# A change to a kernel

A Trainium2 kernel in raw Bass. Each change is traced through the code before it is run; then its result is given, and at the end why.

## The inputs

From the reference program:

~~~python
D_MODEL = 1024
BATCH = 1
SEQ = 256
DEPTH = 1
GRID_W = 64
CTX_LEN = 256
NA_HEAD_DIM = 64
N_NA_HEADS = (D_MODEL // 2) // NA_HEAD_DIM
NA_WIDTH = N_NA_HEADS * NA_HEAD_DIM
NA_WIN_H = 8
NA_WIN_W = 16
NA_QBLOCK_W = 16
NA_KSPAN_W = NA_QBLOCK_W + NA_WIN_W
ROPE_BASE = 10000.0
HG_DK = 128
HG_DV = 128
N_HG_HEADS = (D_MODEL // 2) // HG_DV
HG_KEY_WIDTH = N_HG_HEADS * HG_DK
HG_WIDTH = N_HG_HEADS * HG_DV
HG_CHUNK = 32
MIX_WIDTH = NA_WIDTH + HG_WIDTH
IN_COLS = 3 * NA_WIDTH + 3 * HG_KEY_WIDTH + 2 * HG_WIDTH
N_EXPERTS = 16
EC_CAPACITY_FACTOR = 2
D_EXPERT = ((8 * D_MODEL // 3 + 63) // 64) * 64
RMS_EPS = 1e-6
DEPTH_2 = 2
EPS = 1e-6
A_HEADS = 4
A_HEAD_DIM = 128
A_WIDTH = A_HEADS * A_HEAD_DIM
SHORT_CONV_W = 5
DELTA_CHUNK = 64
B_Q_HEADS = 8
B_KV_HEADS = 2
B_HEAD_DIM = 64
B_GROUP = B_Q_HEADS // B_KV_HEADS
B_WIDTH = B_Q_HEADS * B_HEAD_DIM
B_KV_WIDTH = B_KV_HEADS * B_HEAD_DIM
ROPE_AXIS_PAIRS = B_HEAD_DIM // 4
ROPE_THETA = 10000.0
Q_BLOCK = 128
def setup_inputs(seed=0):
    out = dict(first_inputs(seed))
    for name, value in second_inputs(seed + 1).items():
        if name != "x":
            out[name + "_2"] = value
    return out
def setup_inputs(seed=0):
    import zlib
    import numpy as np
    out = dict(_drawn_inputs(seed))
    spreads = {}
    factors = {'g_post2': 3.549,
     'na_rpb': 2.743,
     'g_mix_post_2': 3.069,
     'g_ffn_post_2': 3.176,
     'hyb_out_norm_2': 3.691,
     'hyb_q_norm_2': 8.0,
     'hyb_k_norm_2': 8.0,
     'conf_b_in_2': 8.0,
     'conf_dw_b_2': 6.138,
     'conf_ln_g_2': 3.679,
     'conf_ln_b_2': 22.199,
     'conf_b_out_2': 6.683}
    for name, (base, spread) in spreads.items():
        noise = np.random.default_rng([zlib.crc32(name.encode()), seed]).standard_normal(out[name].shape)
        drawn = base * np.exp(spread * noise) if base else spread * noise
        out[name] = jnp.asarray(drawn.astype(out[name].dtype))
    for name, factor in factors.items():
        out[name] = (out[name] * factor).astype(out[name].dtype)
    return out
~~~

## The kernel

This version passes the check below. Parts that the changes do not touch are left out, as marked.

~~~python
import numpy as np
import concourse.bass as bass
from concourse import mybir
from contextlib import ExitStack
LAST_STAGE = 99
F32 = mybir.dt.float32
U32 = mybir.dt.uint32
ALU = mybir.AluOpType
ACT = mybir.ActivationFunctionType
AX = mybir.AxisListType
P = 128
D = 1024
KT = D // P
SEQ = 256
TT = SEQ // P
HALF = 512
# ... lines 17 to 33 left out
N_LEVELS = 6
# ... lines 35 to 37 left out
def constants():
# ... lines 39 to 54 left out
    for k in range(N_LEVELS):
        w = 1 << k
        m = (a // (2 * w) == b // (2 * w)) & (a // w % 2 == 1) & (b // w % 2 == 0)
        parts[f"level{k}_0"] = m
        parts[f"level{k}_1"] = m.T
    tok = np.arange(SEQ)
    freq = (10000.0 ** (-np.arange(16, dtype=np.float32) / 16)).astype(np.float32)
    rows = (tok // 64).astype(np.float32)[:, None] * freq
    cols = (tok % 64).astype(np.float32)[:, None] * freq
    cos = np.concatenate([np.cos(rows)] * 2 + [np.cos(cols)] * 2, 1)
    sin = np.concatenate([-np.sin(rows), np.sin(rows), -np.sin(cols), np.sin(cols)], 1)
# ... lines 66 to 72 left out
    at, places = 0, {}
# ... lines 74 to 84 left out
    at, places = 0, {}
# ... lines 86 to 90 left out
ROW_AT, N_ROWS = places_of(ROWS)
def program(nc, T, out):
    ctx = ExitStack()
    with ctx:
# ... lines 95 to 101 left out
        rows = sb("rows", N_ROWS)
# ... lines 103 to 107 left out
        A = sb("arena", 23552)
# ... lines 109 to 118 left out
        def const(name):
            at, n = CONST_AT[name]
            return consts[:, at:at + n]
# ... lines 122 to 124 left out
        def row(name):
            at, n = ROW_AT[name]
            return rows[:, at:at + n]
        def R(at, n):
            return A[:, at:at + n]
# ... lines 130 to 144 left out
        class Line:
            def __init__(self, eng, own):
                self.eng, self.own, self.n, self.given, self.had = eng, S(own), 0, {}, {}
            def run(self, ins):
                ins.then_inc(self.own, 1)
                self.n += 1
                self.eng.wait_ge(self.own, self.n)
            def give(self, ins, tag):
                ins.then_inc(S(tag), 1)
                self.given[tag] = self.given.get(tag, 0) + 1
                self.eng.wait_ge(S(tag), self.given[tag])
            def need(self, tag, times=1, by=1):
                self.had[tag] = self.had.get(tag, 0) + times
                self.eng.wait_ge(S(tag), self.had[tag] * by)
            def need_load(self, tag, times=1):
                self.need(tag, times, 16)
            def take(self, tag):
                b, n = place[tag]
                self.eng.wait_ge(bank_filled[b], n + 1)
                return psum[:, b, :]
            def filled(self, tag):
                b, n = place[tag]
                self.eng.wait_ge(bank_filled[b], n + 1)
            def ready(self, tag):
                b, n = place[tag]
                self.eng.wait_ge(bank_drained[b], n + 1)
            def drain(self, ins, tag):
                b, n = place[tag]
                ins.then_inc(bank_drained[b], 1)
                self.eng.wait_ge(bank_drained[b], n + 1)
# ... lines 175 to 185 left out
        QL, KL, VL, ZG, QB, BKV = 4096, 5120, 7168, 9216, 10240, 11264
# ... lines 187 to 191 left out
        DL, DT_, DTT, DN, DC = E0, E0 + 1024, E0 + 2048, E0 + 3072, E0 + 4096
        VBG, KBG, UU, WW = E0 + 5120, E0 + 6144, E0 + 7168, E0 + 8192
        KTL, QDD, INT = E0 + 9216, E0 + 10240, E0 + 11264
# ... lines 195 to 200 left out
        def G_STATE(d):
            return R(TMPD if d == 0 else VL + 1024, HALF)
        DELTA_PASSES = [(1, 0), (1, 1), (0, 0), (0, 1)]
        def sm(at, n):
            return small[:, at:at + n]
        @block.tensor
        def _(pe):
# ... lines 208 to 220 left out
            def mm(o, lhsT, rhs, start, stop, done=None, signal=None, frees=None):
# ... lines 222 to 227 left out
                elif signal is not None:
                    m.then_inc(S(signal), 1)
                elif frees is not None:
# ... lines 231 to 233 left out
            def transpose(o, i, done=None):
                m = nc.tensor.transpose(o, i, const("ident")[0:i.shape[0], 0:i.shape[0]])
# ... lines 236 to 245 left out
            def modulation(tag, cname):
# ... lines 247 to 259 left out
                if tag == "mod1":
                    line.need_load("consts_loaded")
                for j in range(4):
                    b = fill((tag, "cols", j))
                    for m in range(12):
                        mm(b[:, 2 * m:2 * m + 2], R(MR + m * P, P)[32 * j:32 * j + 2, :],
                           const("ident")[32 * j:32 * j + 2, 32 * j:32 * j + 2], start=True, stop=True,
                           done=(tag, "cols", j) if m == 11 else None)
                for g in range(2):
                    for h in range(2):
                        j, off = divmod(2 * D + g * 3 * D + h * HALF, MODQ)
                        b = fill((tag, "gate", g, h))
                        mm(b, const("first")[32 * j:32 * j + 2, :], R(MR + off, HALF)[32 * j:32 * j + 2, :],
# ... lines 273 to 345 left out
            modulation("mod1", "c1")
# ... lines 347 to 398 left out
            for d in range(2):
                for t in range(TT):
                    b = fill(("hgc", d, t))
                    whole = (1 - t if d == 0 else t)
                    mm(b, const("after" if d == 0 else "before"), ZC(d, t), True, not whole,
                       done=None if whole else ("hgc", d, t))
                    if whole:
                        mm(b, const("ones"), ZC(d, 1 - t), False, True, done=("hgc", d, t))
            b = fill("decay")
            for d in range(2):
                for t in range(TT):
                    for h in range(HG_HEADS):
                        at = ((d * 2 + t) * 4 + h) * 4
                        mm(b[:, at:at + 4], ZL(d, t)[:, h * P:(h + 1) * P], const("chunk32"), True, True,
# ... lines 413 to 421 left out
            for d in range(2):
                for t in range(TT):
                    for kind in ("pre32", "suf32"):
                        b = fill(("hg", kind, d, t))
                        mm(b, const(f"{kind}_{d}"), ZL(d, t), True, True, done=("hg", kind, d, t))
# ... lines 427 to 495 left out
            for e in range(0, N_EXPERTS, 2):
                b = fill(("posb", e))
                for i in range(2):
                    mm(b[:, i * 256:(i + 1) * 256], const("ident")[0:16, e + i:e + i + 1].to_broadcast([16, P]),
# ... lines 500 to 615 left out
            b = fill("gsums")
            b1 = fill("gsums1")
            for t in range(4):
                for d in range(2):
                    at = t * 8 + d * 4
                    g = sm(64 + at, 4)
                    mm(b[:, at:at + 4], const(f"pre64_{d}"), g, True, True)
                    mm(b[:, 32 + at:36 + at], const(f"suf64_{d}"), g, True, True)
            for n in range(2):
                for t in range(4):
                    o = (b[:, 64 + t * 8:72 + t * 8], b1[:, t * 8:t * 8 + 8])[n]
                    mm(o, const("ones")[64 * n:64 * n + 64, :], sm(64 + t * 8, 8)[64 * n:64 * n + 64, :],
                       True, True, done=("gsums", "gsums1")[n] if t == 3 else None)
            line.need("qk_l2")
            for seg, d in DELTA_PASSES:
                lat = seg == 0
                if d == 0:
                    for t in range(TT):
                        tt = seg * 2 + t
                        transpose4(("kT", seg, t), [R(KL + tt * HALF + h * P, P) for h in range(4)])
                        if lat:
                            transpose4(("qTd", t), [R(QL + t * HALF + h * P, P) for h in range(4)])
                    for t in range(TT):
                        line.ready(("kT", seg, t))
                        if lat:
                            line.ready(("qTd", t))
                for t in range(TT):
                    line.need("gtri")
                    b = fill(("dec", seg, d, t))
                    for h in range(4):
                        mm(b[:, h * P:(h + 1) * P], R(DN + t * HALF + h * P, P), const(f"suf64_{d}"), True, True,
                           done=("dec", seg, d, t) if h == 3 else None)
                    b = fill(("gram", seg, d, t))
                    for h in range(4):
                        kt = R(KTT + t * HALF + h * P, P)
                        mm(b[:, h * P:(h + 1) * P], kt, kt, True, True, done=("gram", seg, d, t) if h == 3 else None)
                if lat:
                    for t in range(TT):
                        line.need("gtri2")
                        b = fill(("decT", d, t))
                        for h in range(4):
                            mm(b[:, h * P:(h + 1) * P], R(DC + t * HALF + h * P, P), const(f"pre64_{d}"), True, True,
                               done=("decT", d, t) if h == 3 else None)
                        b = fill(("kq", d, t))
                        for h in range(4):
                            mm(b[:, h * P:(h + 1) * P], R(KTT + t * HALF + h * P, P), R(QTT + t * HALF + h * P, P),
                               True, True, done=("kq", d, t) if h == 3 else None)
                        line.need("qd_ready")
                        transpose4(("qdT", d, t), [R(DTT + t * HALF + h * P, P) for h in range(4)])
# ... lines 665 to 670 stand in the diff
                            mm(b[:, h * P:(h + 1) * P], R(DC + t * HALF + h * P, P), rhs, True, True,
                               done=("n1", seg, d, lv, t) if h == 3 else None)
                    if lv == 0:
                        continue
                    for t in range(TT):
                        line.ready(("n1", seg, d, lv, t))
                        if lv < N_LEVELS - 1:
                            b = fill(("tct", seg, d, lv, t))
                            for h in range(4):
                                mm(b[:, h * P:(h + 1) * P], R(DN + t * HALF + h * P, P), R(DT_ + t * HALF + h * P, P),
                                   True, True, done=("tct", seg, d, lv, t) if h == 3 else None)
                        b = fill(("tctT", seg, d, lv, t))
# ... lines 683 to 688 stand in the diff
                    b = fill(("u", seg, d, t))
                    for h in range(4):
                        mm(b[:, h * P:(h + 1) * P], R(DTT + t * HALF + h * P, P), R(VBG + t * HALF + h * P, P),
                           True, True, done=("u", seg, d, t) if h == 3 else None)
                    b = fill(("w", seg, d, t))
                    for h in range(4):
                        mm(b[:, h * P:(h + 1) * P], R(KBG + t * HALF + h * P, P), R(DTT + t * HALF + h * P, P),
                           True, True, done=("w", seg, d, t) if h == 3 else None)
                for t in range(TT):
                    line.ready(("u", seg, d, t))
                    line.ready(("w", seg, d, t))
                    if lat:
                        line.ready(("qdT", d, t))
                for i in range(4):
                    t, n = divmod(i if d == 0 else 3 - i, 2)
                    r = slice(64 * n, 64 * n + 64)
                    st = R(SST + i % 2 * HALF, HALF)
                    if i == 0:
                        line.need("d_state")
                    else:
                        line.ready(("dkv", seg, d, i - 1))
                    b = fill(("ws", seg, d, i))
                    for h in range(4):
                        mm(b[r, h * P:(h + 1) * P], R(WW + t * HALF + h * P + 64 * n, 64), st[:, h * P:(h + 1) * P],
                           True, True, done=("ws", seg, d, i) if h == 3 else None)
                    if lat:
                        if d == 0 and n == 0:
                            fill(("dlo", t), bank=6 + t)
                        o = psum[:, 6 + t, :]
                        for h in range(4):
                            mm(o[r, h * P:(h + 1) * P], R(QDD + t * HALF + h * P + 64 * n, 64),
                               st[:, h * P:(h + 1) * P], d == 0 and h == 0, False)
                    line.ready(("ws", seg, d, i))
                    b = fill(("dkv", seg, d, i))
                    for h in range(4):
                        mm(b[:, h * P:(h + 1) * P], R(KTL + t * HALF + h * P, P)[r, :],
                           R(VNW + h * P, P)[r, :], True, True, done=("dkv", seg, d, i) if h == 3 else None)
# ... lines 726 to 754 left out
            for name, at, ready in (("mean", CV, "conf_mean_in"), ("var", SQ, "conf_var_in")):
                line.need(ready)
                b = fill(("conf", name))
                for k in range(KT):
                    mm(b[:, 0:256], const("ones"), R(at + k * 256, 256), start=(k == 0), stop=(k == 7),
# ... lines 760 to 775 left out
        def _(v):
            line = Line(v, "dve_own")
            run, give, need, take, drain = line.run, line.give, line.need, line.take, line.drain
            def bc(a, shape):
                return a.to_broadcast(shape)
# ... lines 781 to 839 left out
            def rope(a, c, s, n_heads, tmp):
# ... lines 841 to 843 left out
                for r in range(2):
                    run(v.tensor_tensor(tv[:, :, :, r, :], av[:, :, :, 1 - r, :],
                                        bc(sv[:, :, r, :].unsqueeze(1), [P, n_heads, 2, 16]), ALU.mult))
                a3 = a.rearrange("p (h e) -> p h e", h=n_heads)
                run(v.tensor_tensor(a3, a3, bc(c.unsqueeze(1), [P, n_heads, HEAD]), ALU.mult))
                return v.tensor_tensor(a, a, tmp, ALU.add)
            def attention(tag, bias, o_tag, outs):
                n = TT * 8
                for i in range(n + 2):
# ... lines 853 to 858 left out
                    if i >= 2:
                        j = i - 2
                        ps = take((tag, "pT", j))
                        if j >= 2:
# ... lines 863 to 865 left out
                            else:
                                line.filled((o_tag, jt))
                        drain(v.tensor_copy(R((WT if bias else WT2) + j % 2 * HALF, HALF), ps), (tag, "pT", j))
                        if j % 8 == 7:
# ... lines 870 to 872 left out
                            drain(v.tensor_tensor(outs[jt].rearrange("p (h e) -> p h e", h=8),
                                                  ps.rearrange("p (h e) -> p h e", h=8),
                                                  bc(sm(616 + jt * 8, 8).unsqueeze(2), [P, 8, HEAD]), ALU.mult),
# ... lines 876 to 887 left out
            line.need_load("rows_loaded")
            line.need_load("mb_loaded", 2)
            modulation("mod1", "g_pre1", "g_pre2", True)
# ... lines 891 to 895 left out
            line.filled(("x1", 1, 1))
# ... lines 897 to 906 left out
            for t in range(TT):
                line.filled(("qT", t))
            for which in range(2):
                for t in range(TT):
                    a = R(PL + which * D + t * HALF, HALF)
                    ins = rope(a, const(f"cos{t}"), const(f"sin{t}"), NA_HEADS, R(WP, HALF))
# ... lines 913 to 954 left out
            for d in range(2):
                for t in range(TT):
# ... lines 957 to 959 left out
                    mask = bc(const(f"pre32_{d}").bitcast(U32).unsqueeze(1), [P, 4, P])
                    drain(v.copy_predicated(am, mask, take(tag).rearrange("p (h c) -> p h c", h=4)), tag)
            line.ready("decay")
            for i in range(7):
                for d in range(2):
# ... lines 965 to 969 left out
                    run(v.tensor_tensor(new.rearrange("p (h e) -> p h e", h=4), old.rearrange("p (h e) -> p h e", h=4),
                                        bc(dec, [P, 4, P]), ALU.mult))
                    drain(v.tensor_tensor(new, new, take(("hgkv", i, d)), ALU.add), ("hgkv", i, d))
            def readout(o_tag, squares, gain, gate_tag, gate, outs):
# ... lines 974 to 977 left out
                for t in range(TT):
                    o3 = outs[t].rearrange("p (h e) -> p h e", h=4)
                    tag = (o_tag, t)
                    drain(v.tensor_tensor(o3, take(tag).rearrange("p (h e) -> p h e", h=4),
                                          bc(sm(724 + 4 * t, 4).unsqueeze(2), [P, 4, P]), ALU.mult), tag)
                    run(v.tensor_tensor(o3, o3, bc(gain.unsqueeze(1), [P, 4, P]), ALU.mult))
# ... lines 984 to 994 left out
                    drain(v.tensor_copy(dst, ps.rearrange("p (k n) -> p k n", k=4)), (tag, "T", t, 0))
# ... lines 996 to 1030 left out
            for t in range(TT):
                give(v.tensor_tensor(R(SEL + t * HALF, HALF).rearrange("p (e s) -> p e s", e=16),
                                     bc(const("iota").unsqueeze(1), [P, 16, CAP]),
                                     bc(sm(48 + t * 16, 16).unsqueeze(2), [P, 16, CAP]), ALU.is_equal), "sel")
            for e in range(0, N_EXPERTS, 2):
                drain(v.tensor_scalar(R(SALL + e * 256, 512), take(("posb", e)), const("slot"), None, ALU.is_equal),
# ... lines 1037 to 1073 left out
            line.filled(("x3", 1, 1))
# ... lines 1075 to 1077 left out
            line.filled(("ctx2", 1, 1))
# ... lines 1079 to 1082 left out
            for ff in range(12):
# ... lines 1084 to 1087 left out
                if ff >= 2:
                    line.filled(("qkvT", ff - 2))
# ... lines 1090 to 1117 left out
            for t in range(TT):
                q = R(QB + t * HALF, HALF)
                q3 = q.rearrange("p (h e) -> p h e", h=8)
                run(v.tensor_tensor(q3, q3, bc(sm(576 + 8 * t, 8).unsqueeze(2), [P, 8, HEAD]), ALU.mult))
                run(v.tensor_tensor(q3, q3, bc(row("q_norm").unsqueeze(1), [P, 8, HEAD]), ALU.mult))
                run(rope(q, const(f"cos{t}"), const(f"sin{t}"), 8, tmp))
                give(v.tensor_scalar(q, q, HEAD ** -0.5, None, ALU.mult), "qb_ready")
            for t in range(4):
                k = R(BKV + t * 272 + 16, P)
                k3 = k.rearrange("p (h e) -> p h e", h=2)
                run(v.tensor_tensor(k3, k3, bc(sm(592 + 2 * t, 2).unsqueeze(2), [P, 2, HEAD]), ALU.mult))
                run(v.tensor_tensor(k3, k3, bc(row("k_norm").unsqueeze(1), [P, 2, HEAD]), ALU.mult))
                if t < 2:
                    run(rope(k, const(f"cos{t}"), const(f"sin{t}"), 2, tmp[:, 0:P]))
                dup = R(KDUP + t * 256, 256).rearrange("p (h r e) -> p h r e", h=2, r=2)
                give(v.tensor_copy(dup, bc(k3.unsqueeze(2), [P, 2, 2, HEAD])), "kb_ready")
# ... lines 1134 to 1136 left out
                return sm(at, 32).rearrange("p (t n) -> p t n", t=4)
            run(v.tensor_tensor(s4(64), x8, bc(row("dt_bias").unsqueeze(1), [P, 4, 8]), ALU.add))
            run(v.tensor_scalar(s4(96), s4(64), -1.0, None, ALU.mult))
            run(v.tensor_tensor(s4(96), s4(96), s4(64), ALU.min))
            give(v.tensor_scalar(s4(64), s4(64), 0.0, None, ALU.max), "soft_in")
            need("soft_exp")
            give(v.tensor_scalar(sm(96, 32), sm(96, 32), 1.0, None, ALU.add), "soft_one")
            need("soft_ln")
            run(v.tensor_tensor(sm(64, 32), sm(64, 32), sm(96, 32), ALU.add))
            run(v.tensor_tensor(s4(64), s4(64), bc(sm(160, 8).unsqueeze(1), [P, 4, 8]), ALU.mult))
            give(v.tensor_scalar(sm(64, 32), sm(64, 32), -1.0, None, ALU.mult), "gb_ready")
            attention("gq", False, "gqo", [R(QB + t * HALF, HALF) for t in range(TT)])
            if LAST_STAGE < 11:
                return
            groups = [R(QL + t * HALF, HALF) for t in range(2)] + [R(KL + t * HALF, HALF) for t in range(4)]
            for i, a in enumerate(groups):
                run(v.tensor_tensor(R(TMPD, HALF), a, a, ALU.mult))
                heads_ss(R(TMPD, HALF), 4, P, 716 + 4 * i)
            rms_scale(24, 1.0, 716, 576)
            run(v.tensor_scalar(sm(576, 8), sm(576, 8), P ** -0.5, None, ALU.mult))
            for i, a in enumerate(groups):
                a3 = a.rearrange("p (h e) -> p h e", h=4)
                ins = v.tensor_tensor(a3, a3, bc(sm(576 + 4 * i, 4).unsqueeze(2), [P, 4, P]), ALU.mult)
                if i < 5:
                    run(ins)
                else:
                    give(ins, "qk_l2")
            line.ready("gsums1")
            for seg, d in DELTA_PASSES:
                lat = seg == 0
                if d == 0:
                    for t in range(TT):
                        drain(v.tensor_copy(R(KTT + t * HALF, HALF), take(("kT", seg, t))), ("kT", seg, t))
                        if lat:
                            drain(v.tensor_copy(R(QTT + t * HALF, HALF), take(("qTd", t))), ("qTd", t))
                def per_head(vec):
                    return bc(vec.unsqueeze(2), [P, 4, P])
                def h3(at):
# ... lines 1175 to 1195 stand in the diff
                    for t in range(TT):
                        at = t * 8 + d * 4
                        give(v.tensor_tensor(h3(DC + t * HALF), bc(const(f"suf64_{d}").unsqueeze(1), [P, 4, P]),
                                             per_head(sm(64 + at, 4)), ALU.mult), "gtri2")
                        line.ready(("decT", d, t))
                        tag = ("kq", d, t)
                        run(v.tensor_tensor(h3(INT + t * HALF), h3(INT + t * HALF),
                                            bc(const(f"pre64_{d}").unsqueeze(1), [P, 4, P]), ALU.mult))
                        drain(v.tensor_tensor(R(INT + t * HALF, HALF), R(INT + t * HALF, HALF), take(tag), ALU.mult), tag)
                        give(v.tensor_tensor(h3(DTT + t * HALF), h3(QL + t * HALF), per_head(sm(256 + at, 4)), ALU.mult),
                             "qd_ready")
                        tag = ("qdT", d, t)
# ... lines 1208 to 1225 stand in the diff
                        ps = take(tb)
                        if lv < N_LEVELS - 1:
                            drain(v.tensor_tensor(R(DT_ + t * HALF, HALF), R(DT_ + t * HALF, HALF), take(ta),
                                                  ALU.subtract), ta)
# ... lines 1230 to 1236 stand in the diff
                    give(v.tensor_copy(R(SST, HALF), G_STATE(d)), "d_state")
                for i in range(4):
                    t, n = divmod(i if d == 0 else 3 - i, 2)
                    r = slice(64 * n, 64 * n + 64)
                    old, new = R(SST + i % 2 * HALF, HALF), R(SST + (1 - i % 2) * HALF, HALF)
                    if lat and i >= 1:
                        if (d, i) == (1, 2):
                            line.filled(("dlo", 1))
                        else:
                            need("o_added")
                    tag = ("ws", seg, d, i)
                    drain(v.tensor_tensor(R(VNW, HALF)[r, :], R(UU + t * HALF, HALF)[r, :], take(tag)[r, :],
                                          ALU.subtract), tag)
                    el = sm(320 + n * 32 + (seg * 2 + t) * 8 + d * 4, 4)
                    run(v.tensor_tensor(new.rearrange("p (h e) -> p h e", h=4), old.rearrange("p (h e) -> p h e", h=4),
                                        per_head(el), ALU.mult))
                    tag = ("dkv", seg, d, i)
                    dst = G_STATE(d) if seg == 1 and i == 3 else new
                    drain(v.tensor_tensor(dst, new, take(tag), ALU.add), tag)
                if lat and d == 0:
                    need("o_added")
            readout("dlo", [R(DL + t * HALF, HALF) for t in range(TT)], row("out_norm"), "z_gate",
                    [R(ZG + t * HALF, HALF) for t in range(TT)],
                    [R(E0 + 1024 + t * HALF, HALF) for t in range(TT)])
            if LAST_STAGE < 12:
                return
            mix_T("out2")
            post(fetch_rows(lambda t, c: ("out2", c, t), YF), YF, ZTF, 0)
            normalise(X, YF)
            modulated_T("f0", 8, 24, 0, XT, 256, 0)
            ffn(0)
            post(fetch_rows(lambda t, c: ("ffd0", t, c), YF), YF, ZTF, 1)
            if LAST_STAGE < 13:
                return
            give(v.memset(R(MB, MODQ), 0.0), "mb_zeroed")
            line.need_load("mb_loaded", 2)
            modulation("mod2_1", "g_mix1", "g_ffn1", False)
# ... lines 1274 to 1309 left out
            give(v.tensor_tensor(cv3, cv3, bc(mu.unsqueeze(1), [P, KT, 256]), ALU.subtract), "centred")
# ... lines 1311 to 1313 left out
            give(v.tensor_tensor(cv3, cv3, bc(r_.unsqueeze(1), [P, KT, 256]), ALU.mult), "ln_in")
# ... lines 1315 to 1321 left out
        def _(a):
# ... lines 1323 to 1345 left out
            def attention(tag, wp):
                for i in range(16):
                    need("row_max")
                    ps = take((tag, i))
                    if i >= 2:
                        line.filled((tag, "pT", i - 2))
# ... lines 1352 to 1359 left out
            def mix_T(tag):
                for t in range(TT):
                    ps = take((tag, "T", t, 1))
                    dst = R(XT + 1024, 1024).rearrange("p (k n) -> p k n", k=4)[:, :, t * P:(t + 1) * P]
                    drain(a.copy(dst, ps.rearrange("p (k n) -> p k n", k=4)), (tag, "T", t, 1))
# ... lines 1365 to 1369 left out
            line.need_load("rows_loaded")
# ... lines 1371 to 1377 left out
            for i, c in enumerate((1, 2, 4, 5, 6)):
                for t in range(2, 4):
                    tag = ("in1", c, t)
                    drain(a.copy(R(PC + i * D + (t - 2) * HALF, HALF), take(tag)), tag)
            if LAST_STAGE < 3:
                return
            for t in range(TT):
                for tag, which in ((("qT", t), 0), (("kcT", t), 1)):
                    dst = R(XT + which * 1024, 1024).rearrange("p (i n) -> p i n", i=4)[:, :, t * P:(t + 1) * P]
                    drain(a.copy(dst, take(tag).rearrange("p (i n) -> p i n", i=4)), tag)
            for t in range(TT):
                for tag, which in ((("qrT", t), 2), (("krT", t), 3)):
                    dst = R(XT + which * 1024, 1024).rearrange("p (i n) -> p i n", i=4)[:, :, t * P:(t + 1) * P]
                    drain(a.copy(dst, take(tag).rearrange("p (i n) -> p i n", i=4)), tag)
# ... lines 1392 to 1424 left out
            for d in range(2):
                for t in range(TT):
                    for which, at in ((0, QDT), (1, KDT)):
                        tag = ("hgT", which, d, t)
                        drain(a.copy(R(at + (2 * d + t) * HALF, HALF), take(tag)), tag)
# ... lines 1430 to 1447 left out
            for e in range(N_EXPERTS):
# ... lines 1449 to 1453 left out
                if e:
                    line.filled(("comb", e - 1, 1, 1))
                for half in range(2):
                    tag = ("y", e, half)
                    drain(a.copy(R(YS + half * HALF, HALF), take(tag)), tag)
# ... lines 1459 to 1469 left out
            for ff in range(13):
                if ff < 12:
# ... lines 1472 to 1474 left out
                    drain(a.copy(dst, take(tag).rearrange("p (s n) -> p s n", s=2)[:, 0:n, :]), tag)
                if ff >= 1:
                    f = ff - 1
                    need("conv_sum")
                    co = R(COUT + f % 2 * HALF, SEQ if f < 4 else HALF)
                    give(a.activation(co, co, ACT.Silu), "conv_done")
                    tag = ("qkvT", f)
                    ps = take(tag)
                    kind, h = divmod(f, 4)
                    base, tiles = ((QL, 2), (KL, 4), (VL, 4))[kind]
                    dst = R(base, tiles * HALF).rearrange("p (t n) -> p t n", t=tiles)[:, :, h * P:(h + 1) * P]
                    drain(a.copy(dst, ps.rearrange("p (t n) -> p t n", t=4)[:, 0:tiles, :]), tag)
            if LAST_STAGE < 10:
                return
            root(sm(576, 24))
            for t in range(TT):
                dst = R(QBT, 1024).rearrange("p (i n) -> p i n", i=4)[:, :, t * P:(t + 1) * P]
                drain(a.copy(dst, take(("qbT", t)).rearrange("p (i n) -> p i n", i=4)), ("qbT", t))
            for g in range(2):
                drain(a.copy(R(KBT + g * HALF, HALF), take(("kbT", g))), ("kbT", g))
            need("soft_in")
            run(a.activation(sm(160, 8), row("a_log"), ACT.Exp))
            give(a.activation(sm(96, 32), sm(96, 32), ACT.Exp), "soft_exp")
            need("soft_one")
            give(a.activation(sm(96, 32), sm(96, 32), ACT.Ln), "soft_ln")
            attention("gq", WP2)
            if LAST_STAGE < 11:
                return
            ba = R(BKV, 4 * 272).rearrange("p (t n) -> p t n", t=4)
            run(a.activation(sm(224, 32).rearrange("p (t n) -> p t n", t=4), ba[:, :, 0:8], ACT.Sigmoid))
            for t in range(TT):
                z = R(ZG + t * HALF, HALF)
                give(a.activation(z, z, ACT.Silu), "z_gate")
            root(sm(576, 24))
            drain(a.activation(sm(256, 96), take("gsums")[:, 0:96], ACT.Exp), "gsums")
            drain(a.activation(sm(352, 32), take("gsums1")[:, 0:32], ACT.Exp), "gsums1")
            for seg, d in DELTA_PASSES:
                for t in range(TT):
                    tag = ("dec", seg, d, t)
                    drain(a.activation(R(DL + t * HALF, HALF), take(tag), ACT.Exp), tag)
                if seg == 0:
# ... lines 1516 to 1521 stand in the diff
            mix_T("out2")
            sum_rows(lambda t: R(YF + t * D, D), JKF, lambda t, c: ("out2", c, t))
            need("x_ready", 2)
            sum_rows(lambda t: X[:, t, :], JKF)
            modulated_T("f0", 8, 24, 0, XT, 256, 0)
            ffn(0)
            sum_rows(lambda t: R(YF + t * D, D), JKF, lambda t, c: ("ffd0", t, c))
            if LAST_STAGE < 13:
                return
            need("x_ready", 2)
            sum_rows(lambda t: X[:, t, :], JKF)
            need("mod_cols")
            modulated_T("x4", 0, 0, 0, XT, 256, 0)
            for f in range(KT // 2):
                if f >= 2:
                    line.ready(("conf", f - 2, 0))
                tag = ("conf", f, 1)
                ps = take(tag)
                for i in range(2):
                    ins = a.activation(R(SGF + f % 2 * 512 + i * 256, 256), ps[:, i * 256:(i + 1) * 256], ACT.Sigmoid,
                                       bias=col("conf_b_in")[:, KT + 2 * f + i:KT + 2 * f + i + 1])
                    if i == 0:
                        run(ins)
                    else:
                        drain(ins, tag)
            need("centred")
            give(a.activation(R(SQ, 2048), R(CV, 2048), ACT.Square), "conf_var_in")
            line.ready(("conf", "var"))
            give(a.activation(R(MU + 256, 256), R(MU + 256, 256), ACT.Sqrt), "root_ready")
            need("ln_in")
            for f in range(KT):
                c = R(CV + f * 256, 256)
                give(a.activation(c, c, ACT.Silu, scale=col("ln_g")[:, f:f + 1], bias=col("ln_b")[:, f:f + 1]), "conf_u")
            sum_rows(lambda t: R(YF + t * D, D), JKF, lambda t, c: ("confo", c, t))
            need("x_ready", 2)
            sum_rows(lambda t: X[:, t, :], JKF)
            modulated_T("f1", 8, 24, 0, XT, 256, 0)
            ffn(1)
            sum_rows(lambda t: R(YF + t * D, D), JKF, lambda t, c: ("ffd1", t, c))
        @block.gpsimd
        def _(g):
            line = Line(g, "pool_own")
            if LAST_STAGE < 3:
                return
            line.need_load("bias_loaded")
            b3 = R(BIAS, 4096).rearrange("p (a k) -> p a k", k=64)
            line.give(g.tensor_tensor(b3, b3, const("window").unsqueeze(1).to_broadcast([P, 64, 64]), ALU.add), "bias_ready")
            if LAST_STAGE < 4:
                return
            for i in range(4):
# ... lines 1572 to 1577 stand in the diff
            def load(dst, src, tag):
                s.dma_start(dst, src).then_inc(S(tag), 16)
            by_order = list(order)
            def weights_in(key, *parts):
                n = order[key]
                if n >= RING:
                    freed, times = freed_by[by_order[n - RING]]
                    s.wait_ge(freed, times)
                for src, view in parts:
                    s.dma_start(view(slot(n % RING)), src).then_inc(slot_loaded[n % RING], 16)
            def mod_in(tag, w, k0, k1):
                for k in range(k0, k1):
                    for h in range(2):
                        src = w[k * P:(k + 1) * P, :].rearrange("p (j h n) -> p j h n", j=4, h=2)[:, :, h, :]
                        weights_in((tag, k, h), (src, lambda s: s.rearrange("p (j n) -> p j n", j=4)))
            def proj_in(tag, w, at, n, key):
                for h in range(2):
                    src = w[h * 512:(h + 1) * 512, at:at + n].rearrange("(k p) n -> p k n", p=P)
                    weights_in((tag, key, h), (src, lambda s: s[:, 0:4 * n].rearrange("p (k n) -> p k n", k=4)))
            def pair_in(tag, w, second, pairs):
                for f in range(pairs):
                    for h in range(2):
                        parts = []
                        for u in range(2):
                            src = w[h * 512:(h + 1) * 512, u * second + f * 256:u * second + (f + 1) * 256]
                            parts.append((src.rearrange("(k p) n -> p k n", p=P),
                                          lambda s, u=u: s[:, 0:2048].rearrange("p (k u n) -> p k u n", k=4, u=2)[:, :, u, :]))
                        weights_in((tag, f, h), *parts)
            def down_in(tag, w):
                for i in range((FT + 2) // 3):
                    n = min(3, FT - 3 * i)
                    src = w[i * 384:i * 384 + n * P, :].rearrange("(k p) n -> p k n", p=P)
                    weights_in((tag, i), (src, lambda s, n=n: s[:, 0:n * D].rearrange("p (k n) -> p k n", k=n)))
            def biases(b):
                line.need("mb_zeroed")
                for i in range(2):
                    load(R(MB, MODQ)[i:P:32, :], b.rearrange("(j n) -> j n", j=4), "mb_loaded")
            def post_rows(a, b):
                load(R(PR, D), a.partition_broadcast(P), "post_rows")
                load(R(PR2, D), b.partition_broadcast(P), "post_rows")
# ... lines 1618 to 1631 stand in the diff
            if LAST_STAGE >= 3:
                line.ready(("mod1", "gate", 1, 1))
                rows_in(R(BIAS, 4096), T["bias"], "bias_loaded")
            if LAST_STAGE >= 2:
                for c in range(3, 8):
                    proj_in("in1", T["w_in"], c * 512, 512, c)
            if LAST_STAGE >= 5:
                for c in range(2):
                    proj_in("out1", T["w_out"], c * 512, 512, c)
            for e in range(N_EXPERTS if LAST_STAGE >= 7 else 0):
                for k in range(KT):
                    for u, name in enumerate(("w_gate", "w_up")):
                        weights_in(("expert", e, u, k), (T[name][e, k * P:(k + 1) * P, :], lambda s: s[:, 0:D_EXPERT]))
                for half in range(2):
                    for j in range(4):
                        blk = T["w_down"][e, j * COLG:(j + 1) * COLG, half * HALF:(half + 1) * HALF]
                        weights_in(("down", e, half, j),
                                   (blk[0:QMAIN * P, :].rearrange("(p q) n -> p q n", q=QMAIN),
                                    lambda s: s.rearrange("p (q n) -> p q n", q=6)[:, 0:QMAIN, :]),
                                   (blk[QMAIN * P:COLG, :],
                                    lambda s: s[0:TAIL].rearrange("p (q n) -> p q n", q=6)[:, QMAIN, :]))
            if LAST_STAGE >= 9:
                mod_in("mod2_0", T["w_mod_2"][0], 0, 2)
                biases(T["b_mod_2"][0])
                line.need("x_ready", 4)
                post_rows(T["g_mix_post"][0], T["g_ffn_post"][0])
                rows_in(R(CX, 2048), T["ctx_2"], "ctx_loaded")
                mod_in("mod2_0", T["w_mod_2"][0], 2, KT)
                for i in range(4):
                    weights_in(("qkv", i), (T["hyb_w"][:, i * 384:(i + 1) * 384].rearrange("(k p) n -> p k n", p=P),
                                            lambda s: s.rearrange("p (k n) -> p k n", k=KT)))
                proj_in("hyb", T["hyb_w"], 1536, 512, "z")
                proj_in("hyb", T["hyb_w"], 2064, 512, "q")
                weights_in(("hyb", "bkv"),
                           (T["hyb_w"][:, 2048:2064].rearrange("(k p) n -> p k n", p=P),
                            lambda s: s[:, 0:2176].rearrange("p (k n) -> p k n", k=KT)[:, :, 0:16]),
                           (T["hyb_w"][:, 2576:2832].rearrange("(k p) n -> p k n", p=P),
                            lambda s: s[:, 0:2176].rearrange("p (k n) -> p k n", k=KT)[:, :, 16:272]))
# ... lines 1670 to 1674 left out
            if LAST_STAGE >= 13:
                mod_in("mod2_1", T["w_mod_2"][1], 0, 2)
                biases(T["b_mod_2"][1])
                post_rows(T["g_mix_post"][1], T["g_ffn_post"][1])
                load(R(E0 + 4096, D), T["conf_b_out"].partition_broadcast(P), "bout_loaded")
                mod_in("mod2_1", T["w_mod_2"][1], 2, KT)
# ... lines 1681 to 1698 left out
    T = {name: nc.dram_tensor(name + "_dram", a.shape, mybir.dt.from_np(a.dtype), kind="ExternalInput").ap()
         for name, a in arrays.items()}
# ... lines 1701 to 1704 left out
def layout(i):
# ... lines 1706 to 1729 left out
    return {
        "cols": np.concatenate([parts[n] for n, _ in COLS], 1),
        "rows": np.concatenate([row_parts[n] for n, _ in ROWS]),
# ... lines 1733 to 1735 left out
        "w_mod": i["w_mod"][0], "b_mod": i["b_mod"][0], "g_post1": i["g_post1"][0], "g_post2": i["g_post2"][0],
# ... lines 1737 to 1743 left out
~~~

## The check

Each version is built for the chip and then run in the instruction-level simulator with its race detector on. The run must end, and the outputs must be finite and agree with the reference within bounds. A version can fail by a data race, a semaphore race, a deadlock, NaN or inf, wrong values, a read of memory that it has not written, or a refusal by the build. The simulator fills memory that was never written with NaN and refuses most reads of bytes that still belong to an earlier tile. The race detector takes semaphore waits and drains, with what follows from them, as order. Queue order serves between TensorE's matmuls and transposes, except in the row-tile case below; on another engine it does not order a compute instruction's write after an earlier compute instruction's read, whatever the distance. It also counts as data races, when nothing orders them, two engines on one PSUM bank and 32-partition quadrant, reads included; two matmuls from different row tiles of one tiling mode into one bank and quadrant; and two Pool instructions in which different Q7 cores both read or both write the same 16 partitions, the cores being counted from each operand's start partition. A wait on an engine's compute instruction covers its earlier compute instructions. Most reads of SBUF or PSUM bytes last written under another tensor's name are refused, padding included.

## Change 1, to the kernel above

~~~diff
--- before.py
+++ after.py
@@ -665,6 +665,8 @@
                 for lv in range(N_LEVELS):
                     for t in range(TT):
                         line.need("c_ready")
+                        if lv:
+                            line.ready(("n1" if lv == 1 else "tctT", seg, d, lv - 1, t))
                         b = fill(("n1", seg, d, lv, t))
                         for h in range(4):
                             rhs = const("ident") if lv == 0 else R(DTT + t * HALF + h * P, P)
@@ -683,6 +685,7 @@
                         for h in range(4):
                             mm(b[:, h * P:(h + 1) * P], R(DT_ + t * HALF + h * P, P), R(DN + t * HALF + h * P, P),
                                True, True, done=("tctT", seg, d, lv, t) if h == 3 else None)
+                line.need("kv_scaled", TT)
                 for t in range(TT):
                     line.ready(("tctT", seg, d, N_LEVELS - 1, t))
                 for t in range(TT):
@@ -1175,21 +1178,13 @@
                     return R(at, HALF).rearrange("p (h e) -> p h e", h=4)
                 for t in range(TT):
                     at = (seg * 2 + t) * 8 + d * 4
-                    g, beta = sm(64 + at, 4), sm(224 + at, 4)
-                    eg, es = sm(256 + at, 4), sm(288 + at, 4)
-                    k3, v3 = h3(KL + (seg * 2 + t) * HALF), h3(VL + (seg * 2 + t) * HALF)
+                    g = sm(64 + at, 4)
                     give(v.tensor_tensor(h3(DN + t * HALF), bc(const(f"pre64_{d}").unsqueeze(1), [P, 4, P]),
                                          per_head(g), ALU.mult), "gtri")
-                    run(v.tensor_tensor(h3(VBG + t * HALF), v3, per_head(beta), ALU.mult))
-                    run(v.tensor_tensor(h3(KBG + t * HALF), k3, per_head(beta), ALU.mult))
-                    run(v.tensor_tensor(h3(KBG + t * HALF), h3(KBG + t * HALF), per_head(eg), ALU.mult))
-                    run(v.tensor_tensor(h3(KTL + t * HALF), k3, per_head(es), ALU.mult))
                 for t in range(TT):
                     at = (seg * 2 + t) * 8 + d * 4
                     line.ready(("dec", seg, d, t))
                     tag = ("gram", seg, d, t)
-                    run(v.tensor_tensor(h3(DL + t * HALF), h3(DL + t * HALF),
-                                        bc(const(f"suf64_{d}").unsqueeze(1), [P, 4, P]), ALU.mult))
                     run(v.tensor_tensor(h3(DL + t * HALF), h3(DL + t * HALF), per_head(sm(224 + at, 4)), ALU.mult))
                     drain(v.tensor_tensor(R(DL + t * HALF, HALF), R(DL + t * HALF, HALF), take(tag), ALU.mult), tag)
                 if lat:
@@ -1208,18 +1203,12 @@
                         drain(v.tensor_copy(R(QDD + t * HALF, HALF), take(tag)), tag)
                 ident4 = bc(const("ident").unsqueeze(1), [P, 4, P])
                 for lv in range(N_LEVELS):
-                    for t in range(TT):
-                        give(v.tensor_tensor(h3(DC + t * HALF), h3(DL + t * HALF),
-                                             bc(const(f"level{lv}_{d}").unsqueeze(1), [P, 4, P]), ALU.mult), "c_ready")
-                    for t in range(TT):
-                        tag = ("n1", seg, d, lv, t)
-                        n1 = take(tag).rearrange("p (h e) -> p h e", h=4)
-                        if lv == 0:
+                    if lv == 0:
+                        for t in range(TT):
+                            tag = ("n1", seg, d, lv, t)
+                            n1 = take(tag).rearrange("p (h e) -> p h e", h=4)
                             run(v.tensor_tensor(h3(DT_ + t * HALF), ident4, h3(DC + t * HALF), ALU.subtract))
                             drain(v.tensor_tensor(h3(DTT + t * HALF), ident4, n1, ALU.subtract), tag)
-                        else:
-                            drain(v.tensor_copy(h3(DN + t * HALF), n1), tag)
-                    if lv == 0:
                         continue
                     for t in range(TT):
                         ta, tb = ("tct", seg, d, lv, t), ("tctT", seg, d, lv, t)
@@ -1230,7 +1219,6 @@
                         drain(v.tensor_tensor(R(DTT + t * HALF, HALF), R(DTT + t * HALF, HALF), ps, ALU.subtract), tb)
                 for t in range(TT):
                     drain(v.tensor_copy(R(UU + t * HALF, HALF), take(("u", seg, d, t))), ("u", seg, d, t))
-                    drain(v.tensor_copy(R(WW + t * HALF, HALF), take(("w", seg, d, t))), ("w", seg, d, t))
                 if seg == 1:
                     give(v.memset(R(SST, HALF), 0.0), "d_state")
                 else:
@@ -1516,6 +1504,13 @@
                     for t in range(TT):
                         tag = ("decT", d, t)
                         drain(a.activation(R(INT + t * HALF, HALF), take(tag), ACT.Exp), tag)
+                for lv in range(1, N_LEVELS):
+                    for t in range(TT):
+                        tag = ("n1", seg, d, lv, t)
+                        drain(a.copy(R(DN + t * HALF, HALF), take(tag)), tag)
+                for t in range(TT):
+                    tag = ("w", seg, d, t)
+                    drain(a.copy(R(WW + t * HALF, HALF), take(tag)), tag)
             squares("dlo", DL)
             if LAST_STAGE < 12:
                 return
@@ -1572,6 +1567,37 @@
                 if i == 0:
                     line.filled("decay")
                 line.give(g.memset(R(PC + 2 * D + i * HALF, HALF), 0.0), "am_zeroed")
+            if LAST_STAGE < 11:
+                return
+            def h3(at):
+                return R(at, HALF).rearrange("p (h e) -> p h e", h=4)
+            def per_head(at):
+                return sm(at, 4).unsqueeze(2).to_broadcast([P, 4, P])
+            for seg, d in DELTA_PASSES:
+                for lv in range(N_LEVELS):
+                    for t in range(TT):
+                        if lv == 0:
+                            line.ready(("gram", seg, d, t))
+                            if seg == 0:
+                                line.filled(("decT", d, t))
+                        else:
+                            line.filled(("n1", seg, d, lv - 1, t))
+                            if lv == 1:
+                                line.ready(("n1", seg, d, 0, t))
+                        mask = const(f"level{lv}_{d}").unsqueeze(1).to_broadcast([P, 4, P])
+                        line.give(g.tensor_tensor(h3(DC + t * HALF), h3(DL + t * HALF), mask, ALU.mult), "c_ready")
+                    for t in range(TT):
+                        at = (seg * 2 + t) * 8 + d * 4
+                        k3, v3 = h3(KL + (seg * 2 + t) * HALF), h3(VL + (seg * 2 + t) * HALF)
+                        if lv == 1:
+                            line.ready("gsums")
+                            line.run(g.tensor_tensor(h3(VBG + t * HALF), v3, per_head(224 + at), ALU.mult))
+                        elif lv == 2:
+                            line.run(g.tensor_tensor(h3(KBG + t * HALF), k3, per_head(224 + at), ALU.mult))
+                        elif lv == 3:
+                            line.run(g.tensor_tensor(h3(KBG + t * HALF), h3(KBG + t * HALF), per_head(256 + at), ALU.mult))
+                        elif lv == 4:
+                            line.give(g.tensor_tensor(h3(KTL + t * HALF), k3, per_head(288 + at), ALU.mult), "kv_scaled")
         @block.sync
         def _(s):
             line = Line(s, "sp_own")
@@ -1618,14 +1644,17 @@
             def rows_in(dst, src, tag):
                 load(dst.rearrange("p (t n) -> p t n", t=TT), src.rearrange("(t p) n -> p t n", p=P), tag)
             load(cols[:, :], T["cols"], "cols_loaded")
-            mod_in("mod1", T["w_mod"], 0, 3)
+            mod_in("mod1", T["w_mod"], 0, 4)
             load(consts[:, :], T["consts"], "consts_loaded")
             biases(T["b_mod"])
+            mod_in("mod1", T["w_mod"], 4, 5)
             rows_in(x[:, :], T["x"], "x_loaded")
+            load(rows[:, :], T["rows"].partition_broadcast(P), "rows_loaded")
+            mod_in("mod1", T["w_mod"], 5, 6)
             rows_in(R(CX, 2048), T["ctx"], "ctx_loaded")
+            mod_in("mod1", T["w_mod"], 6, 7)
             post_rows(T["g_post1"], T["g_post2"])
-            load(rows[:, :], T["rows"].partition_broadcast(P), "rows_loaded")
-            mod_in("mod1", T["w_mod"], 3, KT)
+            mod_in("mod1", T["w_mod"], 7, KT)
             if LAST_STAGE >= 2:
                 for c in range(3):
                     proj_in("in1", T["w_in"], c * 512, 512, c)
~~~

### Trace

1. Hunks in order.
- PE levels: a new `line.ready` on `n1` (lv 1) or `tctT` (lv 2 to 5) before each `n1` fill.
- PE after the levels: `line.need("kv_scaled", TT)`.
- DVE pass head: the VBG, KBG and KTL products go, and the suf64 mask on DL goes.
- DVE levels: the DC product and the DN copy go; lv 0 keeps the DT_ and DTT starts.
- DVE: the WW copy goes.
- ACT: copies `n1` to DN for lv 1 to 5, then `w` to WW.
- Pool: DC for all six levels, VBG, KBG and KTL, with `c_ready` and `kv_scaled`.
- SP: the mod1 weight loads are cut up between the other loads, and rows moves ahead of ctx and post_rows.

2. The dropped mask. DL becomes exp(dec)·beta·gram without suf64. Who reads DL in a pass? Only the DC product, multiplied by `level{lv}_{d}`. The level mask is `(a // (2 * w) == b // (2 * w)) & (a // w % 2 == 1) & (b // w % 2 == 0)`. With w = 1 to 32 this stays inside one 64-block with a > b, transposed for d = 1. The suf64 rows are not printed; the matmul with pre64 as one factor and suf64 as the other gives sums over j < m <= i, so suf64 reads as strict order inside 64. The level masks then lie inside it. Can an unmasked entry be inf, making 0·inf? g is softplus times an exp times -1, hence at most 0, so dec is at most 0 and its exp at most 1. Finite, and zeroed later.

3. Pool, pass (1,0), lv 0. t=0: `line.ready(("gram", seg, d, t))` waits for the DVE drain that is the last write of DL tile 0. That DVE instruction came after `line.ready(("dec", ...))`, so ACT's exp is also behind it. DC's old readers in the next pass are `n1` of lv 5; gram is a later PE instruction, so the wait covers them. In segment 0, DVE writes DC through gtri2 and PE reads it in decT; Pool waits `line.filled(("decT", d, t))` for the same t. `c_ready` goes to 1 and 2, and PE needs 1 and 2.

4. Pool, lv 1, a middle level and lv 5. At lv 1, DC tile t is read by PE `n1` lv 0 and by DVE in `ident4 - DC`. Pool waits both filled and ready of `n1` lv 0; the DVE drain comes after the DT_ `run`, so the DC read is over. At lv 3, only PE `n1` lv 2 reads DC, and `line.filled(("n1", seg, d, lv - 1, t))` covers it. At lv 5 the same with lv 4. Per pass 12 gives meet 12 needs, on one producer, so the count cannot be met by another engine.

5. Does PE still see fresh DTT and DT_? Formerly DVE's `c_ready` carried that. Now lv 1 waits `n1` lv 0 drained, which is DVE's DTT write, with DT_ run before it. Lv 2 to 5 wait `tctT` lv-1 drained, and the `tct` subtraction into DT_ is an earlier DVE instruction. For DN, `line.ready(("n1", seg, d, lv, t))` before `tct` now means ACT's copy. Closed by those two waits.

6. DN on ACT. At lv 1 the earlier users are DVE's gtri write and PE's dec read; `take` of `n1` waits for a PE instruction after them. At lv 3, `tct` and `tctT` of lv 2 read DN on PE before `n1` lv 3. On the next pass DVE writes DN again: DVE has taken `tctT` lv 5, which PE issued after `n1` lv 5 was drained by ACT, and that filled mark comes from PE's last reads of that tile. WW: `ws` waits `line.ready(("w", ...))`, and the next ACT write follows a `w` that PE issues after the older `ws`. PSUM into SBUF by an ACT copy is legal.

7. VBG, KBG, KTL on Pool. Inputs: beta at sm 224 from a Sigmoid on ACT, and sm 256 and 288 from the `gsums` exp, 96 wide, so 256 to 351. `line.ready("gsums")` is ACT's drain, later than the Sigmoid. KL comes from DVE's qk_l2 scaling, behind the gram drain. VL comes from ACT copies, earlier than gsums. Old readers (`u`, `w`, `dkv` of the previous pass) precede the `n1` lv 0 that Pool has waited on. KBG is read and rewritten at lv 3, after `line.run` at lv 2 waited for its completion. The Trainium skill's GPSIMD page warns that consecutive Pool instructions are no barrier between Q7 cores; every operand here starts at partition 0 and each is waited on.

8. G_STATE(1) is `VL + 1024`, 8192, which is VL tile 2, the v of segment 1, t=0. DVE writes it in pass (1,1) at i = 3. Might Pool still be reading it? The read is at lv 1; KTL gives `kv_scaled` at lv 4; PE needs 2 per pass before `u`, and DVE takes `dkv` i=3 after that. Closed. In pass (0,d) Pool reads only VL tiles 0 and 1.

9. DL reuse. The next pass's ACT exp overwrites DL while Pool may read it at lv 5? PE issues the next `dec` after needing both lv 5 `c_ready` marks, and ACT takes that `dec`. The last pass's readout into DL takes `dlo`, issued later still.

10. Cycle check. Bank fill order on PE is unchanged. Pool lv 1 needs PE `n1` lv 0 and DVE; PE lv 1 needs Pool lv 1 DC and DVE's drain of `n1` lv 0. ACT's order is dec, decT, n1 lv 1 to 5, w, which matches PE's fill order. `kv_scaled` needs Pool at lv 4, which needs `n1` lv 3, all before PE's wait. No cycle. DVE's `g` survives, and eg and es have no remaining printed use. On Pool, `sm` and `const` are program-level names and the operands are SBUF fp32.

11. SP hunk. Key order in the ring is unchanged: k 0..3, 4, 5, 6, 7. The added risk is SP blocking on a freed slot before consts, b_mod or rows are loaded. PE needs `consts_loaded` only after the k loop, with consts issued after k=3 and before k=4. The loop's stationary operand is `c1`; its preparation and RING are in left-out lines. DVE and ACT wait `rows_loaded`, now behind k=4. If c1 is made from cols before that wait, no cycle forms; cols is issued first, which fits. `biases` needs `mb_zeroed`, whose printed consumers come later. PR and CX are loaded later than before, and their readers wait on counts that are unchanged.

12. Weighing. No printed access lacks an order, and no count is off. The riskiest new access is Pool's rewrite of DC at lv 1, which DVE reads too; `line.ready(("n1", seg, d, 0, t))` closes it. What remains open is whether the left-out c1 preparation can stall the early ring waits, which would be a hang. The forecast is a pass.

Verdict before the run: it passes the check (chance of passing: 88 in 100).

### Result

The version passed the check.

## Why change 1 passed

A near version failed with a data race:

~~~text
RaceCondition: Single-core race (core 0)
WRITE(arena) without proper synchronization with prior op READ(arena) which is PE instruction #4587, but this WRITE is only synchronized with PE instructions through #4578.
Prior Instruction I-5830 :  PE Matmult wait:S[bank4_drained]>=75 out=[dt.float32@psum_set+2048:[[4096, 128], [1, 128]]] in=[dt.float32@arena_set+13312:[[23552, 128], [1, 128]], dt.float32@arena_set+15360:[[23552, 128], [1, 128]]] start_tensor_calc=True stop_tensor_calc=True tile_size=(128, 128) tile_position=(0, 0) 
[cut]
~~~

From that version to this one:

~~~diff
--- before.py
+++ after.py
@@ -666,4 +666,6 @@
                     for t in range(TT):
                         line.need("c_ready")
+                        if lv:
+                            line.ready(("n1" if lv == 1 else "tctT", seg, d, lv - 1, t))
                         b = fill(("n1", seg, d, lv, t))
                         for h in range(4):
~~~

The risky spot is DTT between levels. Before the change DVE itself gave `c_ready` for a level after subtracting the previous level's result from DTT, so PE's wait covered that write. Now Pool gives `c_ready`, and beyond level 1 it waits only for `("n1", seg, d, lv - 1, t)` to be filled; that says nothing about DVE's subtraction. At level 1 its own `line.ready(("n1", seg, d, 0, t))` still covers DVE's DTT write. What orders PE's `n1` read is the added `line.ready(("n1" if lv == 1 else "tctT", seg, d, lv - 1, t))`, met by the drain on DVE's DTT write.

The near version lacks exactly that line. Its message names a PE matmul waiting on bank4_drained, reading arena+13312 and arena+15360. These are likely DTT and DC: they lie 2048 apart, and `n1` fits if E0 is 11264 (E0's line is left out). DN and DT_ are also 2048 apart, but would need E0 = 12288, and INT would then run past the 23552-wide arena.

The later write is likely DVE's subtraction into DTT, synchronised only through PE #4578. From the last `tctT` matmul of t=0, eight matmuls of t=1 follow, so the next level's first `n1` matmul is the ninth: #4587, if waits are not numbered. The rule, from the check's text, is that semaphore waits and what follows from them order two engines.

The trace in hindsight. Step 5 decided it: it asked what replaced DVE's `c_ready` and named the `n1` and `tctT` drains. Step 12 ranked DC at level 1 as riskiest; the near run points likely to DTT instead, which step 5 had closed. Step 2 leaned on the left-out suf64 and pre64 constants, and step 11 on left-out c1 preparation and RING lines. The pass settles both for the simulator: values agreed and nothing hung. The Q7 order in step 7 rests on the waits in `line.run` and `line.give`; the chip was not run.

To carry over. When a producer moves to another engine, list every write that its old semaphore also covered by program order on the old engine, and check that each consumer still waits for those writes, here DTT beside DC.
